# A change to a kernel

A Trainium2 kernel in raw Bass. Each change is traced through the code before it is run; then its result is given, and at the end why.

## The inputs

From the reference program:

~~~python
D_MODEL = 1024
BATCH = 1
SEQ = 256
DEPTH = 2
GRID_W = 64
CTX_LEN = 256
EPS = 1e-6
F32 = jnp.float32
MLA_HEADS = 4
MLA_Q_RANK = 256
MLA_KV_RANK = 128
MLA_NOPE = 64
MLA_ROPE = 32
MLA_V = 64
MLA_QK = MLA_NOPE + MLA_ROPE
Q_BLOCK = 128
ROPE_BASE = 10000.0
HG_HEADS = 4
HG_DK = 64
HG_DV = 64
ML_HEADS = 4
ML_DK = 64
ML_DV = 64
RT_HEADS = 4
RT_DK = 64
RT_DV = 64
CHUNK = 64
N_BRANCH = 4
BRANCH_W = 256
D_FF = 4 * D_MODEL
IN_SIZES = (
    MLA_Q_RANK, MLA_KV_RANK, MLA_ROPE,
    HG_HEADS * HG_DK, HG_HEADS * HG_DV, HG_HEADS * HG_DK, HG_HEADS * HG_DK, HG_HEADS * HG_DV,
    ML_HEADS * ML_DK, ML_HEADS * ML_DK, ML_HEADS * ML_DV, ML_HEADS * ML_DV, 4 * ML_HEADS,
    RT_HEADS * RT_DK, RT_HEADS * RT_DK, RT_HEADS * RT_DV, RT_HEADS * RT_DV,
    N_BRANCH * D_MODEL,
)
IN_WIDTH = sum(IN_SIZES)
kernel_name = 'hybrid_mla_hgrn2_mlstm_retention_dit'
~~~

The reference program's inputs, by name, type and shape:

~~~text
x: float32 [1, 256, 1024]
c: float32 [1, 1024]
ctx: float32 [1, 256, 1024]
c_ctx: float32 [1024]
w_mod: float32 [2, 1024, 6144]
b_mod: float32 [2, 6144]
norm1_g: float32 [2, 1024]
norm2_g: float32 [2, 1024]
w_in: float32 [2, 1024, 7856]
mla_qa_g: float32 [2, 256]
mla_kva_g: float32 [2, 128]
w_uq: float32 [2, 256, 384]
w_ukv: float32 [2, 128, 512]
mla_qn_g: float32 [2, 96]
mla_kn_g: float32 [2, 96]
hg_lb_raw: float32 [2, 256]
hg_norm_g: float32 [2, 64]
ml_gate_b: float32 [2, 16]
ml_norm_g: float32 [2, 64]
rt_decay_logit: float32 [2, 2, 4]
rt_norm_g: float32 [2, 64]
w_branch: float32 [2, 4, 256, 1024]
w_out: float32 [2, 1024, 1024]
w_ff1: float32 [2, 1024, 4096]
w_ff2: float32 [2, 4096, 1024]
~~~

## The kernel

This version passes the check below. Parts that the changes do not touch are left out, as marked.

~~~python
from contextlib import ExitStack
import concourse.bass as bass
from concourse import mybir
ALU = mybir.AluOpType
ACT = mybir.ActivationFunctionType
F32 = mybir.dt.float32
F32R = mybir.dt.float32r
BF16 = mybir.dt.bfloat16
U16 = mybir.dt.uint16
AX_X = mybir.AxisListType.X
P = 128
D = 1024
KD = D // P
LAT = 256
T = 512
DEPTH = 2
HEADS = 4
# ... lines 18 to 20 left out
LEVELS = [1, 2, 4, 8, 16, 32, 64]
# ... lines 22 to 26 left out
IN_COLS = {
# ... lines 28 to 33 left out
MLA, HG, ML, RT = range(4)
# ... lines 35 to 40 left out
class Signal:
    def __init__(self, sem, reached):
        self.sem, self.reached, self.count, self.events = sem, reached, 0, {}
    def up(self, event):
        self.count += 1
        self.events[event] = self.count
        return self.sem, 1
    def at(self, event):
        return self.sem, self.reached.get(event, 1)
# ... lines 50 to 92 left out
def ff_block(l, f):
    half, i = divmod(f, 2 * KD)
# ... lines 95 to 133 left out
def build(nc, io, reached):
    with ExitStack() as ctx:
# ... lines 136 to 138 left out
        def signal(name):
            signals[name] = Signal(ctx.enter_context(nc.semaphore(name)), reached.get(name, {}))
# ... lines 141 to 149 left out
        zero4 = sb("zero4", 4)[:, :]
# ... lines 151 to 175 left out
        def tab(name, rows=P):
            a, b = TF[name]
            return tf[0:rows, a:b]
        def tabb(name):
            a, b = TB[name]
            return tb[:, a:b]
        def prm(l, name, rows=P):
            a, b = PAR[name]
            return par[0:rows, l * NPAR + a:l * NPAR + b]
# ... lines 185 to 209 left out
        def high_of(part):
            return HQ_HI if part == ("in", "hq") else whi[PARTED.index(part) % 2]
# ... lines 212 to 214 left out
        QT = unit(0, 4).rearrange("p (h t) -> p h t", h=HEADS)
        KT = unit(4, 4).rearrange("p (h t) -> p h t", h=HEADS)
        FT = unit(8, 4).rearrange("p (h t) -> p h t", h=HEADS)
        QS = [unit(i, 4).rearrange("p (h t) -> p h t", h=HEADS) for i in (12, 16)]
# ... lines 219 to 222 left out
        HGT = unit(26, 2).rearrange("p (j t) -> p j t", j=2)
        F_AT = {}
        for n, L in enumerate([1, 2, 4, 8, 16, 32, 64, 128]):
            w = 4 * (T // L)
            base = (8 if n % 2 == 0 else 36) * T
            F_AT[L] = arena[:, base:base + w].rearrange("p (h b) -> p h b", h=HEADS)
# ... lines 229 to 232 left out
        LO = unit(34, 2).rearrange("p (j t) -> p j t", j=2)
# ... lines 234 to 246 left out
        RG = unit(6, 2).rearrange("p (j t) -> p j t", j=2)
# ... lines 248 to 262 left out
        product = signal("product")
# ... lines 264 to 279 left out
        s_hd = signal("hgrn_decayed")
        s_hm = signal("hgrn_masked")
# ... lines 282 to 311 left out
        blocks_last = reached.get("block_last", {})
        new_last = {}
        frees = reached.get("frees", {})
        new_frees = {}
        banks = reached.get("banks", {})
        new_banks = {}
        def sources(key):
# ... lines 319 to 324 left out
            if kind == "gate":
# ... lines 326 to 336 left out
            return [(0, 2048, io["w_ff2"][l, :, n * 2048:(n + 1) * 2048])]
        slot_count = [0] * SLOTS
        ready = []
        for n, key in enumerate(plan):
            slot_count[n % SLOTS] += 16 * len(sources(key))
            ready.append(slot_count[n % SLOTS])
        def weights(pe, key, cols=None):
# ... lines 344 to 349 stand in the diff
            eng.wait_ge(*product.at(name))
            return bank_of(name)
        def freed(name, sig, event):
            new_frees[name] = (sig, event)
        def lgam(l, d, h):
            return sm[:, 8 * l + 4 * d + h:8 * l + 4 * d + h + 1]
        def work_of(l):
# ... lines 357 to 359 left out
        def _(pe):
            turn = [0]
            holder = {}
            def bank(name, fixed=None):
                b = ROTATING + fixed if fixed is not None else turn[0] % ROTATING
                turn[0] += fixed is None
                before = holder.get(b)
# ... lines 367 to 384 left out
            def parted(key, l, part, j, x_hi, x_lo, n, first=None, m=P):
                w_hi, w_lo = split(l, part)
                ps = bank(key)
                c = slice(j * P, j * P + m)
# ... lines 389 to 397 left out
            def value_step(l, name, j, k, ps):
                w_hi, w_lo = split(l, ("in", name))
                t = slice(j * P, (j + 1) * P)
# ... lines 401 to 407 left out
            def proj(l, name, j):
# ... lines 409 to 415 left out
                else:
                    parted(key, l, ("in", name), j, M_HI, M_LO,
                           nt if name in ("hq", "hg", "mq", "mo", "rq", "rg", "ql") else T,
# ... lines 419 to 471 left out
            def first_products(l):
                tiles = [(bank((name, l, j)), name, slice(j * P, (j + 1) * P)) for name, j in FIRST_TILES]
# ... lines 474 to 506 left out
            def spread(key, columns, nt, m=P):
                ps = bank(key)
                for s in range(nt):
                    last = pe.matmul(ps[0:m, s * P:(s + 1) * P], columns[:, s:s + 1].broadcast_to([P, m]),
                                     tab("ident"), start=True, stop=True)
                last.then_inc(*product.up(key))
            def merge(l, n, ms=range(KD)):
                nt = T if l == 0 else LAT
                last_round = 1 if l == 0 else 0
                for m in ms:
                    j, i = divmod(m, 2)
                    slot = weights(pe, ("gate", l, n, j))
# ... lines 519 to 536 left out
            def hgrn_level(l, L):
                nch = 4 if l == 0 else 2
                if L == 0:
                    pe.wait_ge(*s_hd.at(("kf", l)))
                    q, k = QT, KT
                else:
                    q, k = QS[LEVELS.index(L) % 2], KT
                    if L > 1:
                        pe.wait_ge(*s_hd.at(("dec", l, L)))
                for c in range(nch):
                    if L and c % 2 == 0:
                        pe.wait_ge(*s_hm.at(("mask", l, L, c // 2)))
# ... lines 549 to 555 left out
                    last.then_inc(*product.up(("hl", l, L, c)))
            def hgrn_cross(l):
                nseg = 2 if l == 0 else 1
                pe.wait_ge(*s_hd.at(("dec", l, 128)))
# ... lines 560 to 572 left out
                pe.wait_ge(*s_hd.at(("dec", l, 256)))
# ... lines 574 to 635 left out
            def mlstm(l):
                nt = T if l == 0 else LAT
                pe.wait_ge(*s_lv.at(("rows", l)))
# ... lines 639 to 695 left out
            def mla_heads(l):
                nt = T if l == 0 else LAT
                nq = nt // P
# ... lines 699 to 770 left out
            def ff_multiply(l, f):
# ... lines 772 to 776 left out
                for j in range(width // P):
# ... lines 778 to 780 left out
                    for k in range(kt):
                        if j == 0 and k % (kt // 2) == 0:
                            pe.wait_ge(*s_wlo.at((l, f, k // (kt // 2))))
                        if f % (2 * KD) == KD:
                            pe.wait_ge(*s_f2.at(("hid", l, 16 * half[0] + k)))
# ... lines 786 to 789 left out
            def ff_first(l):
                nt = T if l == 0 else LAT
                tiles = [(f, j, bank(ff_product(l, f, j))) for f in range(2) for j in range(2)]
                for k in range(KD):
# ... lines 794 to 800 left out
                    pe.wait_ge(*s_hl.at(("hl", l, k)))
# ... lines 802 to 888 left out
        def _(sp):
# ... lines 890 to 916 left out
            for n in range(3, len(plan)):
                load(n)
                if plan[n][0] == "gate" and plan[n][2:] == (HG, 1):
                    l = plan[n][1]
                    sp.wait_ge(*product.at(("o", HG, l, 1 if l == 0 else 0)))
                    sp.wait_ge(*s_hd.at(("dec", l, 256)))
                    sp.dma_start(RTAB, io["tables_rt"]).then_inc(s_rtab.sem, 16)
                if plan[n] == ("in", 1, "hq"):
                    for i, ks in enumerate((slice(0, 6), slice(6, KD))):
                        sp.wait_ge(*s_x.at(("x", 0, 1, ks.stop - 1)))
                        sp.dma_start(io["spill"][:, ks], X[:, ks, 0:LAT]).then_inc(s_spill[i].sem, 16)
                if plan[n][0] == "gate" and plan[n][2:] == (RT, 2):
# ... lines 929 to 941 left out
        def _(act):
            def square(l, w, k):
# ... lines 944 to 948 left out
                act.activation(ACC[:, k, 0:n], X[:, k, 0:n], ACT.Square, scale=D ** -0.5)\
                    .then_inc(*s_sq.up(("sq", l, w, k)))
            def norm(l, w):
                n = T if (w == 0 or l == 0) else LAT
                if w == 0 and l:
                    part_high(l, ("in", "hff"))
                    part_high(l, ("in", "hfb"))
                for k in range(KD) if w or l == 0 else [KD - 1]:
                    if w == 1 and k in (0, 2, 4):
                        part_high(l, ("out", 1 + k // 2))
# ... lines 959 to 961 left out
                if l == 0 and w == 0:
                    first_rows(0)
                    part_high(l, ("in", "hff"))
                    part_high(l, ("in", "hfb"))
# ... lines 966 to 970 left out
                act.activation(r, r, ACT.Exp, scale=-0.5).then_inc(*s_sq.up(("rt", l, w)))
# ... lines 972 to 975 left out
                for k in range(KD):
                    act.wait_ge(*s_nrm.at(("n", l, w, k)))
                    for s in range(n // LAT):
                        a = slice(s * LAT, (s + 1) * LAT)
# ... lines 980 to 983 left out
            def first_rows(i):
# ... lines 985 to 988 left out
                act.activation(SQ[:, 0, 256 * (i % 2):256 * (i % 2) + 256], ps[:, 0:256], ACT.Copy)\
                    .then_inc(*s_row.up(("row", i)))
            def modulation_rows(pack):
                act.wait_ge(*product.at(pack_end(pack)))
                if PACKS.index(pack):
                    act.wait_ge(*product.at(("mcol", PACKS[PACKS.index(pack) - 1])))
                freed(("mrow", pack), "modulation_rows", ("row", pack))
                act.activation(mrow, PS[ROTATING + 1][:, 0:256], ACT.Copy).then_inc(*s_row.up(("row", pack)))
            def part_high(l, part):
                before = before_part(l, part) if part in PARTED else None
                if before:
                    act.wait_ge(*product.at(before))
                raw = weights(act, part_key(l, part))
                hi = high_of(part)
                a, b = IN_COLS[part[1]] if part[0] == "in" else (0, 256)
                h = KD * (b - a) // 2
# ... lines 1005 to 1010 stand in the diff
            def gate_rows(l):
                ps = read(act, ("mgp", l))
                freed(("mgp", l), "projected_scalar", ("mgc", l))
                act.activation(SG[0:32, 0, :], ps[0:32, :], ACT.Copy).then_inc(*s_pa.up(("mgc", l)))
            def merged_high(l, ks):
                nt = T if l == 0 else LAT
                for k in ks:
                    act.wait_ge(*s_ma.at(("acc", l, MLA, k)))
                    act.activation(A_HI[:, k, 0:nt], ACC[:, k, 0:nt], ACT.Copy).then_inc(*s_mh.up(("a", l, k)))
            def split_high(l, f):
# ... lines 1021 to 1025 left out
                for x in range(2):
                    a = slice(1024 * x, 1024 * (x + 1))
                    act.activation(ff_parts(l, f)[0][:, a], raw[:, a], ACT.Copy).then_inc(*s_whi.up((l, f, x)))
# ... lines 1029 to 1040 left out
            def evac(l, name, j):
                nt = T if l == 0 else LAT
                key = (name, l, j)
                if name in ("hff", "hfb"):
                    ps = read(act, key)
                    r = 0 if name == "hff" else 64
                    for i in range(2):
                        src = ps[64 * i:64 * i + 64, :]
                        act.activation(KT[r:r + 64, 2 * j + i, :], src, ACT.Sigmoid, scale=-1.0)
                        last = act.activation(FT[r:r + 64, 2 * j + i, :], src, ACT.Sigmoid)
                elif name == "hq":
                    ps = read(act, key)
                    for i in range(2):
                        for r in (0, 64):
                            last = act.activation(QT[r:r + 64, 2 * j + i, 0:nt], ps[64 * i:64 * i + 64, 0:nt], ACT.Silu)
                elif name == "hg":
                    ps = read(act, key)
                    last = act.activation(HGT[:, j, 0:nt], ps[:, 0:nt], ACT.Silu)
                elif name == "mo":
# ... lines 1060 to 1068 left out
            def hgrn_cross(l):
                n = T if l == 0 else LAT
                act.wait_ge(*product.at(("hl", l, 64, 3 if l == 0 else 1)))
                for j in range(2):
                    for d in range(2):
# ... lines 1074 to 1077 left out
                        act.activation(o, i, ACT.Copy).then_inc(*s_hx.up(("x128", l, j, d)))
                for h in range(HEADS):
                    ps = read(act, ("h256", l, h))
                    freed(("h256", l, h), "hgrn_cross", ("x256", l, h))
                    act.activation(XP2[:, h, :], ps[:, :], ACT.Copy).then_inc(*s_hx.up(("x256", l, h)))
            def branch(n, l):
# ... lines 1084 to 1094 left out
                for g in rounds:
                    act.wait_ge(*s_ov.at(("sum", n, l, g)))
                    act.activation(broot[:, g, :], bsum[:, g, :], ACT.Sqrt, bias=tab("eps"), scale=1.0 / HD)\
                        .then_inc(*s_oa.up(("ort", n, l, g)))
            def merge(l, n, ms=range(KD)):
                nt = T if l == 0 else LAT
                for m in ms:
                    if m % 2 == 0:
                        part_high(l, next_part(("gate", n, m // 2)))
                    ps = read(act, ("gt", l, n, m))
                    freed(("gt", l, n, m), "merge_gate", ("sg", l, n, m))
                    i = MERGES.index((l, n, m))
# ... lines 1107 to 1112 left out
            def log_sigmoid_parts(a, b, src):
                act.activation(a, src, ACT.Abs).then_inc(*s_la.up(("ls", "abs", act_step[0])))
                act.wait_ge(*s_la.at(("ls", "abs", act_step[0])))
                act.activation(a, a, ACT.Exp, scale=-1.0).then_inc(*s_la.up(("ls", "exp", act_step[0])))
# ... lines 1117 to 1126 left out
            def mlstm(l):
# ... lines 1128 to 1131 left out
                act.activation(EMT[:, 0:nt // P, :], ps[:, 0:nt // 2].rearrange("p (s g) -> p s g", g=64), ACT.Exp,
                               scale=-1.0).then_inc(*s_la.up(("em", l)))
                for h in range(HEADS):
                    for d in range(2):
                        act.wait_ge(*s_lv.at(("dist", l, h, d)))
                        act.activation(LE[d][:, 0:nb, :], LE[d][:, 0:nb, :], ACT.Exp, scale=-1.0)\
# ... lines 1138 to 1144 left out
            def retention_decay(l, h):
# ... lines 1146 to 1150 left out
                for d, far in enumerate((RADF, RADB)):
                    act.activation(RD[h % 2][d], far, ACT.Exp, scale=lgam(l, d, h)).then_inc(*s_ra.up(("e", l, h, d)))
# ... lines 1153 to 1157 left out
            def mla_latents(l):
# ... lines 1159 to 1163 left out
                act.activation(AKV, ps[:, :], ACT.Copy).then_inc(*s_aa.up(("kvc", l)))
# ... lines 1165 to 1168 left out
                for h in range(HEADS):
                    act.activation(AK[64:96, h, :], ps[0:32, :], ACT.Copy).then_inc(*s_aa.up(("rope", l, h)))
                for j in range(2):
                    ps = read(act, ("ql", l, j))
                    act.activation(AQL[:, j, 0:nt], ps[:, 0:nt], ACT.Copy).then_inc(*s_aa.up(("qlc", l, j)))
# ... lines 1174 to 1180 left out
                act.activation(aroot[:, 0:4], ps[:, 0:4], ACT.Sqrt, bias=tab("eps"), scale=1.0 / 128)\
# ... lines 1182 to 1184 left out
                act.activation(aroot[:, 4:4 + nt // P], ps[:, 0:nt // P], ACT.Sqrt, bias=tab("eps"), scale=1.0 / 256)\
                    .then_inc(*s_aa.up(("qlrt", l)))
            def mla_head_norms(l):
# ... lines 1188 to 1190 left out
                for x in range(2):
                    n = nt if x == 0 else T
                    for h in range(HEADS):
# ... lines 1194 to 1196 left out
                        act.activation(AP_[h][0:QK, 0:n], (AQ, AK)[x][0:QK, h, 0:n], ACT.Square, scale=QK ** -0.5)\
# ... lines 1198 to 1200 left out
                for x in range(2):
# ... lines 1202 to 1211 left out
                    for h in range(HEADS):
                        r = AP_[h][0:QK, 0:n]
                        act.wait_ge(*s_aa.at(("hln", l, x, h)))
                        act.activation(r, r, ACT.Exp, scale=-0.5).then_inc(*s_aa.up(("hrt", l, x, h)))
                merge(l, ML, [4])
            def mla_exp(l, h, g, n):
                w = T if g == 0 else LAT
                for i in range(2):
# ... lines 1220 to 1225 left out
                    act.activation(AP_[c][:, 0:w], ps[:, 0:w], ACT.Exp, bias=sm[:, 52 + c:53 + c], scale=QK ** -0.5,
                                   accum_out=asum[:, g, 4 * i + h:4 * i + h + 1]).then_inc(*s_aa.up(("exp", l, h, g, i)))
            def mla_turned(l, h, g, n):
                s0 = 0 if g == 0 else 2
                for i in range(2):
# ... lines 1231 to 1235 left out
                    act.activation(APT[n % 2][:, s0:4, i * P:(i + 1) * P],
                                   ps[:, :].rearrange("p (s t) -> p s t", s=4)[:, s0:4, :], ACT.Copy)\
# ... lines 1238 to 1244 left out
            for l in range(DEPTH):
                norm(l, 0)
                part_high(l, ("in", "hq"))
                part_high(l, ("in", "hv"))
                if l:
                    modulation_rows(PACKS[5])
# ... lines 1251 to 1262 stand in the diff
                    evac(l, name, j)
                hgrn_cross(l)
                for name, j in FILL[128]:
                    evac(l, name, j)
                part_high(l, ("in", "rk"))
                gate_rows(l)
                mlstm_gates(l)
                part_high(l, ("in", "rv"))
                if l == 0:
                    modulation_rows(PACKS[0])
                part_high(l, ("in", "rg"))
                branch(HG, l)
                part_high(l, ("gate", HG, 0))
# ... lines 1276 to 1281 left out
                part_high(l, ("in", "ql"))
                branch(ML, l)
                part_high(l, ("gate", ML, 0))
# ... lines 1285 to 1295 left out
                for g in range(2 if l == 0 else 1):
                    ps = read(act, ("ot", MLA, l, g))
                    freed(("ot", MLA, l, g), "branch_raw", ("copied", MLA, l, g))
                    act.activation(OUT[:, MLA % 2, :, g * LAT:(g + 1) * LAT],
                                   ps[:, :].rearrange("p (j t) -> p j t", j=2), ACT.Copy)\
# ... lines 1301 to 1321 left out
        def _(dve):
            def norm(l, w):
# ... lines 1324 to 1334 left out
                for k in range(KD):
                    if l == 0 and w == 0 and k and k % 2 == 0:
                        first_modulation(k // 2)
                    for s in range(n // LAT):
                        a = slice(s * LAT, (s + 1) * LAT)
                        last = dve.scalar_tensor_tensor(out=raw[:, k, a], in0=X[:, k, a], scalar=coefv[:, l, w, k, s:s + 1],
                                                        in1=RS[:, 0, a], op0=ALU.mult, op1=ALU.mult)
# ... lines 1342 to 1345 left out
            def input_low(l, w, k):
# ... lines 1347 to 1351 left out
                for s in range(n // LAT):
                    a = slice(s * LAT, (s + 1) * LAT)
# ... lines 1354 to 1356 left out
                last.then_inc(*s_hl.up((("ml", "hl")[w], l, k)))
# ... lines 1358 to 1364 left out
            def part_low(l, part):
# ... lines 1366 to 1370 left out
                for x in range(2):
                    c = slice(h * x, h * (x + 1))
# ... lines 1373 to 1386 left out
            def split_low(l, f):
# ... lines 1388 to 1390 left out
                for x in range(2):
                    a = slice(1024 * x, 1024 * (x + 1))
# ... lines 1393 to 1401 left out
            def first_modulation(i):
# ... lines 1403 to 1406 left out
                dve.tensor_tensor(m, ps[:, 0:8].rearrange("p (j x s) -> p j x s", j=2, x=2),
                                  b.unsqueeze(3).broadcast_to([P, 2, 2, 2]), ALU.add).then_inc(*s_mod.up(("first", i)))
                dve.wait_ge(*s_mod.at(("first", i)))
                k = slice(2 * i, 2 * i + 2)
                dve.scalar_tensor_tensor(out=coefv[:, 0, 0, k], in0=modv[:, 0, 8 + 2 * i:10 + 2 * i, :], scalar=1.0,
                                         in1=prm(0, "g1")[:, k].unsqueeze(2).broadcast_to([P, 2, 2]),
                                         op0=ALU.add, op1=ALU.mult).then_inc(*s_mod.up(("coef", 0, 0, i)))
                dve.wait_ge(*s_mod.at(("coef", 0, 0, i)))
            def modulation(pack):
# ... lines 1416 to 1418 left out
                m = slice(2 * b, 2 * b + 2 * n)
                dve.tensor_tensor(modv[:, l, m, :].rearrange("p (x j) s -> p j x s", j=2),
                                  ps[:, 0:4 * n].rearrange("p (j x s) -> p j x s", j=2, x=n),
                                  prm(l, "bmod")[:, m].rearrange("p (x j) -> p j x", j=2).unsqueeze(3).broadcast_to([P, 2, n, 2]),
                                  ALU.add).then_inc(*s_mod.up(pack))
                for w, scale in ((0, 4), (1, 16)):
                    if (l or w) and b <= scale < b + n:
                        dve.wait_ge(*s_mod.at(pack))
                        if pack[1] + n < scale + 4:
                            continue
                        dve.scalar_tensor_tensor(out=coefv[:, l, w], in0=modv[:, l, 24 * w + 8:24 * w + 16, :], scalar=1.0,
                                                 in1=prm(l, ("g1", "g2")[w]).unsqueeze(2).broadcast_to([P, KD, 2]),
                                                 op0=ALU.add, op1=ALU.mult).then_inc(*s_mod.up(("coef", l, w)))
                        dve.wait_ge(*s_mod.at(("coef", l, w)))
            def evac(l, name, j):
# ... lines 1434 to 1438 left out
                elif name == "mv":
# ... lines 1440 to 1442 left out
                elif name in ("mq", "rq"):
                    ps = read(dve, key)
                    last = dve.tensor_copy({"mq": LQ, "rq": RQ}[name][:, j, 0:nt], ps[:, 0:nt])
# ... lines 1446 to 1448 left out
                elif name == "mk":
                    ps = read(dve, key)
                    last = dve.tensor_scalar(LK[:, j, :], ps[:, :], HD ** -0.5, None, ALU.mult)
                elif name == "mg":
                    ps = read(dve, key)
                    last = dve.tensor_tensor(gates, ps[:, 0:64].rearrange("p (s g) -> p s g", s=4),
                                             prm(l, "gb").unsqueeze(1).broadcast_to([P, 4, 16]), ALU.add)
# ... lines 1456 to 1459 left out
            def hgrn_gates(l):
# ... lines 1461 to 1464 left out
                oml, lb = lbt[:, 8 + 4 * l:12 + 4 * l], (lbt[:, 4:8] if l else zero4)
                for h in range(HEADS):
                    dve.tensor_scalar(KT[:, h, :], KT[:, h, :], oml[:, h:h + 1], None, ALU.mult)
                    last = dve.tensor_scalar(FT[:, h, :], FT[:, h, :], oml[:, h:h + 1], lb[:, h:h + 1], ALU.mult, ALU.add)
                last.then_inc(*s_hd.up(("kf", l)))
            def hgrn_place(l, L):
                if l == 0 and L == 1:
                    dve.wait_ge(s_masks.sem, 16)
                for c in range(4 if l == 0 else 2):
                    ps = read(dve, ("hl", l, L, c))
                    freed(("hl", l, L, c), "hgrn_probs", ("pt", l, L, c))
                    src = ps[:, :].rearrange("p (h t) -> p h t", h=HEADS)
                    if L == 0:
                        last = dve.tensor_tensor(PT[:, :, c, :], src, tab("ident").unsqueeze(1).broadcast_to([P, 4, P]),
                                                 ALU.mult)
                    else:
                        if c == 0:
                            dve.wait_ge(*s_hp.at(("pt", l, 0 if L == 1 else L // 2, 3 if l == 0 else 1)))
                        i = LEVELS.index(L)
                        mask = pair_mask[:, i * P:(i + 1) * P].unsqueeze(1).broadcast_to([P, 4, P])
                        last = dve.copy_predicated(PT[:, :, c, :], mask, src)
                    last.then_inc(*s_hp.up(("pt", l, L, c)))
            def hgrn_decay0(l):
                nt = T if l == 0 else LAT
                dve.wait_ge(*s_hd.at(("kf", l)))
# ... lines 1490 to 1531 stand in the diff
                for g in rounds:
                    if n == MLA:
                        continue
                    dve.wait_ge(*s_oa.at(("osq", n, l, g)))
                    dve.tensor_reduce(bsum[:, g, :], SQ[:, g, :].rearrange("p (x f) -> p x f", f=HD), AX_X, ALU.add)\
                        .then_inc(*s_ov.up(("sum", n, l, g)))
                for g in rounds:
# ... lines 1539 to 1553 left out
                    dve.tensor_tensor(RS[:, g, :].rearrange("p (x f) -> p x f", f=HD),
                                      src.rearrange("p (x f) -> p x f", f=HD),
                                      r.unsqueeze(2).broadcast_to([P, 8, HD]), ALU.mult)\
                        .then_inc(*s_ov.up(("on", n, l, g)))
                if n in (HG, ML):
                    part_low(l, ("gate", n, 0))
                for g in rounds:
                    a = slice(g * LAT, (g + 1) * LAT)
                    if n == MLA:
                        continue
                    gate = {HG: HGT, ML: LO, RT: RG}[n]
                    name = {HG: "hg", ML: "mo", RT: "rg"}[n]
# ... lines 1566 to 1568 left out
                    for j in range(2):
                        last = dve.scalar_tensor_tensor(out=OUT[:, n % 2, j, a], in0=ps[:, j * 256:(j + 1) * 256],
                                                        scalar=gain, in1=gate[:, j, a], op0=ALU.mult, op1=ALU.mult)
                    last.then_inc(*s_og.up(("og", n, l, g)))
            def merge(l, n, ms=range(KD)):
                nt = T if l == 0 else LAT
                for m in ms:
                    if m % 2 == 0:
                        part_low(l, next_part(("gate", n, m // 2)))
# ... lines 1578 to 1580 left out
                    g = SG[:, MERGES.index((l, n, m)) % 3, 0:nt]
                    dve.tensor_tensor(ACC[:, m, 0:nt] if n == HG else g, ps[:, 0:nt], g, ALU.mult)\
# ... lines 1583 to 1615 left out
            def mlstm_rows(l):
                rows = slice(0, 64)
# ... lines 1618 to 1620 left out
                dve.tensor_copy(SQ[rows, 0, :], ps[rows, :]).then_inc(*s_lv.up(("grow", l)))
                dve.wait_ge(*s_lv.at(("grow", l)))
                dve.memset(RS[rows, 0, :], 0.0).then_inc(*s_lv.up(("mz", l)))
# ... lines 1624 to 1633 left out
                freed(("lT", l, 1), "mlstm_vector", ("rows", l))
                dve.tensor_tensor(RS[rows, 1, :], ps[rows, :], RS[rows, 0, :], ALU.add).then_inc(*s_lv.up(("rows", l)))
            def mlstm(l):
                nt = T if l == 0 else LAT
                nb = 6 if l == 0 else 4
                for h in range(HEADS):
# ... lines 1640 to 1651 left out
                    for d in range(2):
                        dve.wait_ge(*s_lp.at(("mask", l, h, d)))
                        for b in range(nb // 2):
                            ps = read(dve, ("lqk", l, h, b))
                            e = LE[d][:, 2 * b:2 * b + 2, :]
                            last = dve.tensor_tensor(e, ps[:, :].rearrange("p (s t) -> p s t", s=2), e, ALU.mult)
# ... lines 1658 to 1661 left out
            def mlstm_out(l, h):
                n = 4 if l == 0 else 2
                for d in range(2):
# ... lines 1665 to 1672 left out
                    dve.scalar_tensor_tensor(out=t, in0=den, scalar=-1.0, in1=t, op0=ALU.mult, op1=ALU.max)\
# ... lines 1674 to 1683 left out
                    dve.tensor_tensor(out, o[:, :, 0:HD], t.unsqueeze(2).broadcast_to([P, n, HD]), ALU.mult)\
# ... lines 1685 to 1691 left out
            def retention_turn(l):
                for x, src in enumerate((RQ, RK)):
# ... lines 1694 to 1698 left out
                    dve.tensor_tensor(tmp, ps[:, :].rearrange("p (j t) -> p j t", j=2),
                                      RSIN.unsqueeze(1).broadcast_to([P, 2, LAT]), ALU.mult).then_inc(*s_rv.up(("sin", l, x)))
                    dve.tensor_tensor(v, v, RCOS.unsqueeze(1).broadcast_to([P, 2, LAT]), ALU.mult)\
# ... lines 1702 to 1705 left out
            def retention(l):
                for h in range(HEADS):
# ... lines 1708 to 1711 left out
                    for b in range(3 if l == 0 else 2):
                        ps = read(dve, ("rqk", l, h, b))
                        d = RD[h % 2][0][:, 512 * (b % 2):512 * (b % 2) + 512]
                        last = dve.scalar_tensor_tensor(out=RPTS[h % 2][:, 2 * b:2 * b + 2, :].rearrange("p s t -> p (s t)"),
                                                        in0=ps[:, :], scalar=HD ** -0.5, in1=d, op0=ALU.mult, op1=ALU.mult)
# ... lines 1717 to 1721 left out
            def mla_latents(l):
# ... lines 1723 to 1732 left out
                dve.scalar_tensor_tensor(out=AKV, in0=AKV, scalar=prm(l, "kva"), in1=ps[:, :],
                                         op0=ALU.mult, op1=ALU.mult).then_inc(*s_av.up(("kvn", l)))
                ps = read(dve, ("qlb", l))
                freed(("qlb", l), "mla_vector", ("qln", l))
                for j in range(2):
                    last = dve.scalar_tensor_tensor(out=AQL[:, j, 0:nt], in0=AQL[:, j, 0:nt], scalar=prm(l, "qa")[:, j:j + 1],
                                                    in1=ps[:, 0:nt], op0=ALU.mult, op1=ALU.mult)
# ... lines 1740 to 1752 left out
            def mla_head_norms(l):
                nt = T if l == 0 else LAT
                merge(l, ML, [2, 3])
                for x in range(2):
                    src = (AQ, AK)[x]
                    n = nt if x == 0 else T
                    for h in range(HEADS):
                        dve.wait_ge(*s_aa.at(("hrt", l, x, h)))
                        dve.scalar_tensor_tensor(out=src[0:QK, h, 0:n], in0=src[0:QK, h, 0:n],
                                                 scalar=prm(l, ("qn", "kn")[x], QK), in1=AP_[h][0:QK, 0:n],
                                                 op0=ALU.mult, op1=ALU.mult).then_inc(*s_av.up(("hn", l, x, h)))
                merge(l, ML, [4])
            def mla_turn(l, x, j):
# ... lines 1766 to 1771 left out
                dve.tensor_tensor(tmp, ps[0:QK, :].rearrange("p (j t) -> p j t", j=2),
                                  ASIN.unsqueeze(1).broadcast_to([QK, 2, LAT]), ALU.mult)\
                    .then_inc(*s_av.up(("sin", l, x, j)))
                dve.tensor_tensor(v, v, ACOS.unsqueeze(1).broadcast_to([QK, 2, LAT]), ALU.mult)\
# ... lines 1776 to 1779 left out
            def mla_max(l, h, g, n):
                w = T if g == 0 else LAT
                for i in range(2):
# ... lines 1783 to 1786 left out
                    dve.tensor_scalar(sm[:, 52 + c:53 + c], sm[:, 48 + c:49 + c], -(QK ** -0.5), None, ALU.mult)\
                        .then_inc(*s_av.up(("nmax", l, h, g, i)))
            def residual(l, product_key, event):
# ... lines 1790 to 1794 left out
                for s in range(nt // LAT):
                    a = slice(s * LAT, (s + 1) * LAT)
                    last = dve.scalar_tensor_tensor(out=X[:, m, a], in0=ps[:, a],
                                                    scalar=modv[:, l, 16 + 24 * w + m, s:s + 1], in1=x[:, m, a],
                                                    op0=ALU.mult, op1=ALU.add)
# ... lines 1800 to 1805 left out
            dve.memset(zero4, 0.0).then_inc(*s_mod.up("zero"))
# ... lines 1807 to 1809 left out
            for l in range(DEPTH):
                dve.tensor_copy(sm[:, 8 * l:8 * l + 8], prm(l, "dec")).then_inc(*s_rv.up(("deccopy", l)))
            dve.wait_ge(*s_sil.at("lb"))
            dve.tensor_scalar(lbt[:, 8:12], zero4, -1.0, 1.0, ALU.mult, ALU.add)
            dve.tensor_scalar(lbt[:, 12:16], lbt[:, 4:8], -1.0, 1.0, ALU.mult, ALU.add).then_inc(*s_mod.up("oml"))
            dve.wait_ge(*s_mod.at("oml"))
            for l in range(DEPTH):
# ... lines 1817 to 1821 left out
                part_low(l, ("in", "hv"))
                hgrn_gates(l)
                if l:
                    modulation(PACKS[5])
                part_low(l, ("in", "hg"))
                for j in range(4):
                    evac(l, "hv", j)
# ... lines 1829 to 1843 stand in the diff
                mlstm_gates(l)
                part_low(l, ("in", "rv"))
                for j in range(2):
                    evac(l, "rk", j)
                mlstm_columns(l)
                for j in range(4):
                    evac(l, "rv", j)
# ... lines 1851 to 1887 left out
                for f in range(FF_STEPS):
                    kind, _, b, *half = ff_block(l, f)
# ... lines 1890 to 1895 left out
                    else:
                        if f == FF_STEPS - 1 and l + 1 < DEPTH:
                            part_low(l + 1, ("in", "hff"))
                            part_low(l + 1, ("in", "hfb"))
                        if half[0]:
                            dve.wait_ge(*s_x.at(("half", l, 1, b)))
                        residual(l, ("f2", l, b, half[0]), (("half", "x")[half[0]], l, 1, b))
                        if half[0] and b > 1 and l + 1 < DEPTH:
                            sum_square(l + 1, 0, b - 1)
                    if f - 1 in FF_PACKS and l == 0:
# ... lines 1906 to 1921 stand in the diff
                    pool.wait_ge(*s_mv.at(("mp", l, n, m)))
                    before = MERGES[MERGES.index((l, n, m)) - KD]
                    if before[1] != HG:
                        pool.wait_ge(*s_ma.at(("acc", *before)))
                    pool.tensor_tensor(ACC[:, m, 0:nt], ACC[:, m, 0:nt], SG[:, MERGES.index((l, n, m)) % 3, 0:nt], ALU.add)\
                        .then_inc(*s_ma.up(("acc", l, n, m)))
            def hidden(l, m):
# ... lines 1929 to 1933 left out
                pool.tensor_tensor(SG[:, m % 3, 0:nt], r, r, ALU.mult).then_inc(*s_fp.up(("sq", l, m)))
            def mlstm(l):
                for h in range(HEADS):
                    for d in range(2):
                        pool.wait_ge(*s_la.at(("exp", l, h, d)))
                        m = tabb(("mf", "mb")[d]).rearrange("p (s t) -> p s t", s=2)
                        parts = (0, 4) if l == 0 else (0,)
                        for b in parts:
                            e = LE[d][:, b:b + 2, :]
                            last = pool.tensor_tensor(e, e, m, ALU.mult)
                        last.then_inc(*s_lp.up(("mask", l, h, d)))
# ... lines 1945 to 1953 left out
            def retention_decay(l, h):
                for d in range(2):
                    pool.wait_ge(*s_ra.at(("e", l, h, d)))
                    e = RD[h % 2][d]
                    pool.tensor_tensor(e[:, 0:512], e[:, 0:512], tabb(("mf", "mb")[d]), ALU.mult)\
                        .then_inc(*s_rp.up(("dm", l, h, d)))
                pool.wait_ge(*s_rp.at(("dm", l, h, 1)))
                f, b = RD[h % 2]
                pool.tensor_tensor(f, f, b, ALU.add).then_inc(*s_rp.up(("d", l, h)))
            def retention(l):
                for h in range(HEADS):
                    merge(l, ML, ML_FILL[h])
                    if h + 2 < HEADS:
# ... lines 1967 to 1974 stand in the diff
                merge(l, ML, range(5))
                retention(l)
                merge(l, RT)
                merge(l, MLA)
                for m in range(32):
                    hidden(l, m)
# ... lines 1981 to 1983 left out
def tables():
# ... lines 1985 to 1998 left out
    def turn(m, start, half):
        for i in range(half):
            m[start + half + i, start + i] = -1
            m[start + i, start + half + i] = 1
# ... lines 2003 to 2013 left out
    for i, a in enumerate(ang):
        for half in range(2):
            r = 64 + 16 * i + 8 * half
# ... lines 2017 to 2027 left out
    for i, L in enumerate(LEVELS):
        right = ((p[None] // L) % 2 == 1) == (p[:, None] < 64)
        tb[:, TB["qm"][0] + i * P:TB["qm"][0] + (i + 1) * P] = right
# ... lines 2031 to 2033 left out
def kernel(x, c, ctx, c_ctx, w_mod, b_mod, norm1_g, norm2_g, w_in, mla_qa_g, mla_kva_g, w_uq, w_ukv,
# ... lines 2035 to 2041 left out
    def blocks(w, kt, spans):
        w = np.asarray(w).reshape(kt, P, -1)
        return np.concatenate([w[:, :, a:b].transpose(1, 0, 2).reshape(P, -1) for a, b in spans], 1)
# ... lines 2045 to 2048 left out
    spans = sorted(IN_COLS.values()) + [(a, a + 256) for a in range(GATES0, GATES0 + 4 * D, 256)]
    tf, tb, tm, tr = tables()
    params = np.zeros((P, DEPTH * NPAR), np.float32)
    for l in range(DEPTH):
# ... lines 2053 to 2072 left out
        put("dec", np.tile(np.asarray(rt_decay_logit[l]).reshape(1, 8), (P, 1)))
    tokens = np.concatenate([np.asarray(x)[0], np.asarray(ctx)[0]], 0)
    arrays = {
# ... lines 2076 to 2079 left out
        "w_in": layers(lambda l: blocks(w_in[l], KD, spans)),
# ... lines 2081 to 2105 left out
~~~

## The check

Each version is built for the chip and then run in the instruction-level simulator with its race detector on. The run must end, and the outputs must be finite and agree with the reference within bounds. A version can fail by a data race, a semaphore race, a deadlock, NaN or inf, wrong values, a read of memory that it has not written, or a refusal by the build. The simulator fills memory that was never written with NaN and refuses most reads of bytes that still belong to an earlier tile.

## Change 1, to the kernel above

~~~diff
--- before.py
+++ after.py
@@ -344,6 +344,10 @@
             n = place[key]
             pe.wait_ge(loaded[n % SLOTS].sem, ready[n])
             return ring[:, (n % SLOTS) * SLOT:(n % SLOTS + 1) * SLOT]
+        FW, BW = slice(0, 64), slice(64, 128)
+        def halves(a, rows, t0, t1, L, side):
+            v = a[rows, :, t0:t1].rearrange("p h (b two t) -> p h b two t", two=2, t=L)[:, :, :, side, :]
+            return v[:, :, :, 0] if L == 1 else v
         def bank_of(name):
             return PS[banks.get(name, 0)]
         def read(eng, name):
@@ -1005,6 +1009,24 @@
                 for x in range(2):
                     act.activation(hi[:, h * x:h * (x + 1)], raw[:, h * x:h * (x + 1)], ACT.Copy)\
                         .then_inc(*s_mh.up(("w", l, part, x)))
+            def mask_zeros(l, L):
+                i = LEVELS.index(L)
+                for g in range(2 if l == 0 else 1):
+                    if L > 2:
+                        act.wait_ge(*product.at(("hl", l, L // 4, 2 * g + 1)))
+                    for rows, side in ((FW, 0), (BW, 1)):
+                        v = halves(QS[i % 2], rows, g * LAT, (g + 1) * LAT, L, side)
+                        z = zero4[rows, 0:1].unsqueeze(2).broadcast_to([64, HEADS, P // L]) if L == 1 else \
+                            zero4[rows, 0:1].unsqueeze(2).unsqueeze(3).broadcast_to([64, HEADS, P // L, L])
+                        act.activation(v, z, ACT.Copy)
+            def mask(l, L):
+                i = LEVELS.index(L)
+                act.wait_ge(*s_hd.at(("decq", l, L)))
+                for g in range(2 if l == 0 else 1):
+                    for rows, side in ((FW, 1), (BW, 0)):
+                        v, q = [halves(x, rows, g * LAT, (g + 1) * LAT, L, side) for x in (QS[i % 2], QT)]
+                        last = act.activation(v, q, ACT.Copy)
+                    last.then_inc(*s_hm.up(("mask", l, L, g)))
             def gate_high(l):
                 raw = weights(act, ("in", l, "mg"))[:, 0:KD * 16].rearrange("p (k c) -> p k c", k=KD)
                 act.activation(MG_W[:, :, 0:16], raw, ACT.Copy).then_inc(*s_mh.up(("mg", l)))
@@ -1251,12 +1273,19 @@
                 for name in ("hff", "hfb", "hq"):
                     for j in range(2):
                         evac(l, name, j)
-                for name in ("hg", "mq"):
-                    part_high(l, ("in", name))
+                part_high(l, ("in", "hg"))
+                mask_zeros(l, 1)
+                mask(l, 1)
+                mask_zeros(l, 2)
+                part_high(l, ("in", "mq"))
                 for name, j in FILL[0]:
                     evac(l, name, j)
-                for name in ("mk", "mv", "mo"):
-                    part_high(l, ("in", name))
+                for L in LEVELS[1:]:
+                    mask(l, L)
+                    if L < 64:
+                        mask_zeros(l, 2 * L)
+                    for name in {2: ("mk",), 4: ("mv",), 16: ("mo",)}.get(L, ()):
+                        part_high(l, ("in", name))
                 gate_high(l)
                 part_high(l, ("in", "rq"))
                 for name, j in FILL[64]:
@@ -1490,42 +1519,38 @@
                 dve.wait_ge(*product.at(("hl", l, 0, 3 if l == 0 else 1)))
                 dve.tensor_tensor(QT[:, :, 0:nt], QT[:, :, 0:nt], FT[:, :, 0:nt], ALU.mult)\
                     .then_inc(*s_hd.up(("decq", l, 1)))
-            def hgrn_decay(l, L):
-                nt = T if l == 0 else LAT
+            def scale(a, rows, t0, t1, L, side):
+                v = halves(a, rows, t0, t1, L, side)
+                f = F_AT[L][rows, :, t0 // L:t1 // L].rearrange("p h (b two) -> p h b two", two=2)[:, :, :, 1 - side]
+                if L > 1:
+                    f = f.unsqueeze(3).broadcast_to([64, HEADS, (t1 - t0) // (2 * L), L])
+                return dve.tensor_tensor(v, v, f, ALU.mult)
+            def gate_product(l, L):
+                if L > 1:
+                    dve.wait_ge(*s_hd.at(("decx" if l else "dec", l, L)))
+                f = F_AT[L].rearrange("p h (b two) -> p h b two", two=2)
+                dve.tensor_tensor(F_AT[2 * L], f[:, :, :, 0], f[:, :, :, 1], ALU.mult).then_inc(*s_hd.up(("gate", l, 2 * L)))
+            def query_decay(l, L):
+                nq = T if l == 0 and L < 128 else LAT
                 if L < 128:
                     dve.wait_ge(*s_hm.at(("mask", l, L, 1 if l == 0 else 0)))
                 else:
                     dve.wait_ge(*product.at(("h128", l, 1, 1)))
-                dve.wait_ge(*s_hd.at(("gate", l, L) if L > 1 else ("decq", l, L)))
-                def half(a, rows, t0, t1, side):
-                    return a[rows, :, t0:t1].rearrange("p h (b two t) -> p h b two t", two=2, t=L)[:, :, :, side, :]
-                def gate(rows, t0, t1, side):
-                    f = F_AT[L][rows, :, t0 // L:t1 // L].rearrange("p h (b two) -> p h b two", two=2)[:, :, :, side]
-                    return f.unsqueeze(3).broadcast_to([64, HEADS, (t1 - t0) // (2 * L), L])
-                def scale(a, rows, t0, t1, side):
-                    v = half(a, rows, t0, t1, side)
-                    f = gate(rows, t0, t1, 1 - side)
-                    if L == 1:
-                        v, f = v[:, :, :, 0], f[:, :, :, 0]
-                    return dve.tensor_tensor(v, v, f, ALU.mult)
-                fw, bw = slice(0, 64), slice(64, 128)
-                nq = nt if L < 128 else LAT
-                scale(QT, fw, 0, nq, 1)
-                scale(QT, bw, 0, nq, 0).then_inc(*s_hd.up(("decq", l, 2 * L)))
+                dve.wait_ge(*s_hd.at(("decq", l, L)))
+                if L > 1:
+                    dve.wait_ge(*s_hd.at(("gate", l, L)))
+                scale(QT, FW, 0, nq, L, 1)
+                scale(QT, BW, 0, nq, L, 0).then_inc(*s_hd.up(("decq", l, 2 * L)))
+            def key_decay(l, L):
+                if L < 128:
+                    dve.wait_ge(*product.at(("hl", l, L, 3 if l == 0 else 1)))
                 if L > 1:
                     dve.wait_ge(*s_hd.at(("decx" if l else "dec", l, L)))
-                if L == 128:
-                    scale(KT, fw, LAT, T, 0)
-                    scale(KT, bw, LAT, T, 1).then_inc(*s_hd.up(("dec", l, 256)))
-                    return
-                f = F_AT[L].rearrange("p h (b two) -> p h b two", two=2)
-                dve.tensor_tensor(F_AT[2 * L], f[:, :, :, 0], f[:, :, :, 1], ALU.mult).then_inc(*s_hd.up(("gate", l, 2 * L)))
-                dve.wait_ge(*product.at(("hl", l, L, 3 if l == 0 else 1)))
-                spans = [(0, T)] if l == 0 else [(0, LAT), (LAT, T)]
+                spans = [(LAT, T)] if L == 128 else [(0, T)] if l == 0 else [(0, LAT), (LAT, T)]
                 for t0, t1 in spans:
-                    scale(KT, fw, t0, t1, 0)
-                    last = scale(KT, bw, t0, t1, 1)
-                    last.then_inc(*s_hd.up((("dec", "decx")[t0 > 0], l, 2 * L)))
+                    scale(KT, FW, t0, t1, L, 0)
+                    last = scale(KT, BW, t0, t1, L, 1)
+                    last.then_inc(*s_hd.up((("dec", "decx")[t0 > 0 and L < 128], l, 2 * L)))
             def branch(n, l):
                 gain = prm(l, {HG: "hgn", ML: "mln", RT: "rtn"}[n]) if n != MLA else None
                 rounds = range(2 if l == 0 else 1)
@@ -1829,15 +1854,22 @@
                 hgrn_place(l, 0)
                 hgrn_decay0(l)
                 part_low(l, ("in", "mq"))
+                query_decay(l, 1)
+                gate_product(l, 1)
                 for L in LEVELS:
-                    hgrn_decay(l, L)
+                    if L < 64:
+                        query_decay(l, 2 * L)
+                    key_decay(l, L)
+                    if L < 64:
+                        gate_product(l, 2 * L)
                     hgrn_place(l, L)
                     for name, j in FILL[L]:
                         evac(l, name, j)
                     for name in {1: ("mk",), 4: ("mv",), 16: ("mo",), 64: ("rq",)}.get(L, ()):
                         part_low(l, ("in", name))
                 gate_low(l)
-                hgrn_decay(l, 128)
+                query_decay(l, 128)
+                key_decay(l, 128)
                 part_low(l, ("in", "rk"))
                 for name, j in (("rq", 0), ("rq", 1), ("mg", 0)):
                     evac(l, name, j)
@@ -1906,16 +1938,6 @@
                         modulation(FF_PACKS[f - 1])
         @block.gpsimd
         def _(pool):
-            def masks(l, L):
-                nch = 4 if l == 0 else 2
-                i = LEVELS.index(L)
-                m = tabb("qm")[:, i * P:(i + 1) * P].unsqueeze(1).unsqueeze(1).broadcast_to([P, HEADS, 2, P])
-                pool.wait_ge(*s_hd.at(("decq", l, L)))
-                for g in range(nch // 2):
-                    if L > 2:
-                        pool.wait_ge(*product.at(("hl", l, L // 4, 2 * g + 1)))
-                    v = [x[:, :, 2 * g * P:(2 * g + 2) * P].rearrange("p h (c t) -> p h c t", t=P) for x in (QS[i % 2], QT)]
-                    pool.tensor_tensor(*v, m, ALU.mult).then_inc(*s_hm.up(("mask", l, L, g)))
             def merge(l, n, ms=range(KD)):
                 nt = T if l == 0 else LAT
                 for m in ms:
@@ -1967,8 +1989,6 @@
                         retention_decay(l, h + 2)
             pool.wait_ge(s_masks.sem, 16)
             for l in range(DEPTH):
-                for L in LEVELS:
-                    masks(l, L)
                 mlstm(l)
                 retention_decay(l, 0)
                 retention_decay(l, 1)
~~~

### Trace

1. Hunks in order.
- Hunk 1 adds `FW`, `BW` and `halves`, a strided view.
- Hunk 2 adds `mask_zeros` and `mask` on ScalarE: writes `QS`, reads `zero4` and `QT`, waits on `product` and `s_hd`, increments `s_hm`.
- Hunk 3 interleaves them with `part_high` of mq, mk, mv, mo.
- Hunk 4 splits `hgrn_decay` into `query_decay`, `gate_product` and `key_decay` (QT, KT, F_AT, `s_hd`).
- Hunk 5 reorders their calls on VectorE.
- Hunks 6 and 7 remove the GpSimd `masks`.

2. Shapes. For L=1, `a[rows, :, 0:256]` becomes [64,4,128,2,1]. Selecting side and then `[:, :, :, 0]` gives [64,4,128]. The zero operand is [64,1] unsqueezed and broadcast to [64,4,128]. For L=8 the view is [64,4,16,8], and P // 8 = 16 matches. For L=64 it is [64,4,2,64]. In `scale`, L=128 over 256..512 reads F_AT columns 2..4, giving [64,4,1,1], then [64,4,1,128]. All are at most a partition dim and three free dims. Input and output share their partitions, and ScalarE may read and write SBUF.

3. Do the two writes make the same masked query as the product? The table has `right = ((p[None] // L) % 2 == 1) == (p[:, None] < 64)`: odd blocks kept on rows 0..63, even blocks on rows 64..127. `mask` copies (FW,1) and (BW,0); `mask_zeros` clears (FW,0) and (BW,1). Together they cover every element of 256 columns per g. With l=1 only g=0 is written, and PE reads chunks 0 and 1 only. The contents are identical.

4. Is `zero4` written before ScalarE reads it? `dve.memset(zero4, 0.0)` stands before the layer loop, and VectorE later passes `dve.wait_ge(*s_mod.at("oml"))` on values made from it. ScalarE's `norm(0,0)` waits on `s_nrm`, raised by VectorE afterwards. The order is closed well before `mask_zeros(0, 1)`.

5. Reuse of the two QS slots. LEVELS indices put 1, 4, 16, 64 in slot 0 and 2, 8, 32 in slot 1. `mask_zeros(l, 4)` waits on `("hl", l, 1, 2*g+1)`, for chunks 1 and 3 in layer 0; PE consumed level 1 by then, having itself waited on mask 1. `mask(l, 4)` has no such wait, but comes later on ScalarE, a strict FIFO according to the Trainium skill's PSUM page. Level 64 waits on level 16. This closes.

6. Levels 1 and 2 zero their slots with no wait, earlier than GpSimd wrote them. Could layer 0's later tenant of units 12..19 still be in use when layer 1 begins? ScalarE has already waited on layer 1's `s_nrm`, hence behind VectorE's layer 0 residuals, and on `product` of hff, hfb, hq, behind PE's feed-forward reads. GpSimd's hidden results had to be consumed for those products. In layer 0 any norm scratch would be consumed before the hff products. The full arena map is left out; no printed line shows a tenant in the new window.

7. Visibility to PE. `last.then_inc(*s_hm.up(("mask", l, L, g)))` follows the zero writes and the first-half copy on the same queue, so PE's wait at c=0 and c=2 covers all four regions. Only ScalarE now raises `s_hm`, so its count has one increasing source.

8. QT. `mask(l, 1)` waits on decq 1, which `hgrn_decay0` raises after the level 0 products. `query_decay(l, 1)` waits on the last mask event, scales QT and raises decq 2; `mask(l, 2)` waits on that. Middle trip: query_decay(16) waits on mask 16 and decq 16, then raises decq 32. Last: query_decay(128) waits on h128, decq 128 and gate 128. No read of QT overlaps a write.

9. F_AT aliasing. F_AT[1], [4], [16], [64] start at unit 8; [2], [8], [32], [128] at unit 36. gate_product(2) writes F_AT[4] over F_AT[1]; key_decay(1) reads F_AT[1] just before it, and the product waits on dec 2 (decx in layer 1). query_decay(1)'s read is closed by decq 2 in query_decay(2). gate_product(64) overwrites at unit 36 after dec 64, so key_decay(32) has finished. gate_product(1) fills unit 36 after FT's final values, which `hgrn_decay0` waited on through kf.

10. KT. key_decay(L) waits on all level L products and dec L. In layer 1, for L below 128, PE needs dec only for columns 0..255; the second span raises decx. For L=128 the name falls back to dec, matching `("dec", l, 256)`. KT at 128 is written after the h128 wait, since query_decay(128) precedes it. gate L is awaited in query_decay(L), before key_decay(L) reads F_AT[L].

11. Deadlock question: does dec 2, whose count now includes decq 4, depend on PE's level 2? decq 4 needs mask 2, needing decq 2 and mask 1, needing level 0 only. So level 2 can start. Generally query_decay(2L) needs mask 2L, whose zero step needs hl of L/2; key_decay(L/2) already required that one trip earlier. The cycle does not form.

12. Weight parts. VectorE needs mk at the end of L=1; ScalarE supplies it after mask 2 and hl 1, before any need of place(1). mv is wanted after L=4 and supplied after mask 4 and hl 2; mo after L=16, supplied after mask 16 and hl 8. query_decay(32) waits on mask 32, behind mo's conversion. mq's conversion follows mask 1, while VectorE asks for it after decay0. FILL contents and `before_part` are left out, but no printed order contradicts these.

13. PSUM banks. FILL[0] evacuations follow mask 1 only, which needs no level 1 bank. key_decay(L) waiting before place(L) needs four level products held; the removed code also waited on hl before placing, so bank demand there is unchanged.

14. GpSimd's removed waits. Its next work, `mlstm`, waits on `s_la` exp; `retention_decay` waits on `s_ra`; merges wait on `s_mv`. `pool.wait_ge(s_masks.sem, 16)` remains for the mf and mb tables. Nothing it touches leaned on decq.

15. Weighing. The riskiest new access is the unguarded zeroing of QS for levels 1 and 2 in layer 1, closed by the hff, hfb, hq products and `s_nrm` that ScalarE has passed. The second is the F_AT overwrite, closed by the dec wait in `gate_product`. The left-out arena map and FILL lists leave some doubt; the forecast is a pass.

Verdict before the run: it passes the check (chance of passing: 85 in 100).

### Result

The version passed the check. It also gave the right result on a Trainium2 chip.

## Why change 1 passed

A near version failed with a data race:

~~~text
RaceCondition: Single-core race (core 0)
WRITE(arena) without proper synchronization with prior op READ(arena) which is DVE instruction #88, but this WRITE is only synchronized with DVE instructions through #85.
Prior Instruction I-12313 : DVE TensorTensor wait:S[product]>=32 out=[dt.float32@arena_set+2048:[[23040, 64], [2, 1024]]] in=[dt.float32@arena_set+2048:[[23040, 64], [2, 1024]], dt.float32@arena_set+4097:[[23040, 64], [2, 1024]]] op=AluOpType.mult 
[cut]
~~~

From that version to this one:

~~~diff
--- before.py
+++ after.py
@@ -1528,5 +1528,5 @@
             def gate_product(l, L):
                 if L > 1:
-                    dve.wait_ge(*s_hd.at(("gate", l, L)))
+                    dve.wait_ge(*s_hd.at(("decx" if l else "dec", l, L)))
                 f = F_AT[L].rearrange("p h (b two) -> p h b two", two=2)
                 dve.tensor_tensor(F_AT[2 * L], f[:, :, :, 0], f[:, :, :, 1], ALU.mult).then_inc(*s_hd.up(("gate", l, 2 * L)))
~~~

The easiest place to break is the reuse of F_AT storage. F_AT[4] takes 512 elements from unit 8, which lie over head 0 of F_AT[1]. `key_decay(l, 1)` still reads F_AT[1] immediately before `gate_product(l, 2)` overwrites it.

The printed version keeps this right with `dve.wait_ge(*s_hd.at(("decx" if l else "dec", l, L)))`. That event is raised by the last key scale of the previous level; layer 1 needs `decx` because its keys are scaled in two spans.

The near version waited on `("gate", l, L)`. Its message gives DVE #88 as output arena+2048 with step 2 and inputs at 2048 and 4097. Those are KT (unit 4) and the odd blocks of F_AT[1] (unit 8 plus 1), so #88 is the forward half of `key_decay(0, 1)`. Counting back over two `query_decay(2)` instructions puts `gate_product(0, 1)` at #85, the point the message says the write is synchronized through. The writer's id is cut; it is likely `gate_product(0, 2)`.

The deciding rule is from the message: the checker does not take VectorE queue order as ordering a write after an earlier read. The skill's VectorE page measures only read-after-write. The near version on a chip: not run.

The trace in hindsight. Step 9 decided it: it found F_AT[4] over F_AT[1], saw `key_decay(1)` read "just before it", and closed the overlap with dec, or decx in layer 1. The near version's race falls on exactly that pair.

Step 13 is false for layer 1: "needs four level products held" is true of layer 0, while layer 1 waits on event 1 and has two.

Steps 4, 6, 12 and 13 rest partly on left-out lines: the `s_nrm` increment, the arena map, `before_part` and FILL. The pass settles those doubts for this simulator run, and the chip gave the right result. Step 15 ranked the QS zeroing above the F_AT overwrite; no printed run shows the QS zeroing failing.

To carry over. When a change splits and reorders steps on one VectorE queue that alternate between two shared buffers, check that each overwrite waits on the last reader of the old contents, not merely on the producer of its own input.
